# A change to a kernel

A Trainium2 kernel in Tile. Each change is traced through the code before it is run; then its result is given, and at the end why.

## The inputs

From the reference program:

~~~python
D_MODEL = 1024
BATCH = 1
SEQ = 512
DEPTH = 2
HEAD_DIM = 64
ROPE_THETA = 500000.0
ROPE_FRAC = 4
QBLK = 128
EPS = 1e-6
DIFF_HEADS = 4
DIFF_DC = HEAD_DIM // 2
DIFF_DV = HEAD_DIM
MLSTM_HEADS = 4
MLSTM_DQK = HEAD_DIM
MLSTM_DV = HEAD_DIM
MLSTM_CHUNK = 64
CONV_W = 4
SB_HEADS = 4
SB_D = HEAD_DIM
DSA_HEADS = 4
DSA_D = HEAD_DIM
IDX_HEADS = 8
IDX_D = 32
DSA_TOPK_MAX = 256
N_BRANCH = 4
BRANCH_W = 4 * HEAD_DIM
D_FF = 2816
N_IN = sum(w for _, w in IN_COLS)
kernel_name = "hybrid_gated_diff_mlstm_stickbreak_dsa"
_drawn_inputs = setup_inputs
def setup_inputs(seed: int = 0) -> dict:
    key = jax.random.key(seed)
    ks = jax.random.split(key, 24)
    nrm = lambda k, shape, s: jax.random.normal(k, shape, jnp.float32) * s
    gain = lambda k, shape: 1.0 + 0.01 * jax.random.normal(k, shape, jnp.float32)
    ml_w = 2 * MLSTM_HEADS * MLSTM_DQK
    i_bias = nrm(ks[10], (DEPTH, MLSTM_HEADS), 0.1)
    f_bias = jnp.linspace(3.0, 6.0, MLSTM_HEADS)[None, :] + nrm(ks[11], (DEPTH, MLSTM_HEADS), 0.1)
    positions = (jnp.arange(SEQ, dtype=jnp.int32)[None, :]
                 + jax.random.randint(ks[1], (BATCH, 1), 0, 1024, dtype=jnp.int32))
    return {
        "x": nrm(ks[0], (BATCH, SEQ, D_MODEL), 1.0),
        "positions": positions,
        "ffn1_norm": gain(ks[2], (DEPTH, D_MODEL)),
        "ffn1_w_gu": nrm(ks[3], (DEPTH, D_MODEL, 2 * D_FF), D_MODEL ** -0.5),
        "ffn1_w_down": nrm(ks[4], (DEPTH, D_FF, D_MODEL), D_FF ** -0.5),
        "mix_norm": gain(ks[5], (DEPTH, D_MODEL)),
        "w_in": nrm(ks[6], (DEPTH, D_MODEL, N_IN), D_MODEL ** -0.5),
        "diff_qk_norm": gain(ks[7], (DEPTH, 2, DIFF_DC)),
        "diff_lambda": nrm(ks[8], (DEPTH, 4, DIFF_DC), 0.1),
        "diff_head_norm": gain(ks[9], (DEPTH, DIFF_DV)),
        "ml_conv_w": nrm(ks[12], (DEPTH, CONV_W, ml_w), CONV_W ** -0.5),
        "ml_conv_b": nrm(ks[13], (DEPTH, ml_w), 0.01),
        "ml_gate_bias": jnp.stack([i_bias, f_bias], axis=1),
        "ml_head_norm": gain(ks[14], (DEPTH, MLSTM_DV)),
        "dsa_qk_norm": gain(ks[15], (DEPTH, 2, DSA_D)),
        "w_branch": nrm(ks[16], (DEPTH, N_BRANCH, BRANCH_W, D_MODEL), BRANCH_W ** -0.5),
        "w_out": nrm(ks[17], (DEPTH, D_MODEL, D_MODEL), D_MODEL ** -0.5),
        "ffn2_norm": gain(ks[18], (DEPTH, D_MODEL)),
        "ffn2_w_gu": nrm(ks[19], (DEPTH, D_MODEL, 2 * D_FF), D_MODEL ** -0.5),
        "ffn2_w_down": nrm(ks[20], (DEPTH, D_FF, D_MODEL), D_FF ** -0.5),
    }
def setup_inputs(seed=0):
    import zlib
    import numpy as np
    out = dict(_drawn_inputs(seed))
    spreads = {}
    factors = {'ffn1_norm': 6.032,
     'mix_norm': 3.633,
     'diff_qk_norm': 8.0,
     'diff_head_norm': 36.435,
     'ml_conv_b': 47.793,
     'ml_head_norm': 40.606,
     'dsa_qk_norm': 8.0,
     'ffn2_norm': 8.0}
    for name, (base, spread) in spreads.items():
        noise = np.random.default_rng([zlib.crc32(name.encode()), seed]).standard_normal(out[name].shape)
        drawn = base * np.exp(spread * noise) if base else spread * noise
        out[name] = __import__('jax').numpy.asarray(drawn.astype(out[name].dtype))
    for name, factor in factors.items():
        out[name] = (out[name] * factor).astype(out[name].dtype)
    return out
~~~

## The kernel

This version passes the check below. Parts that the changes do not touch are left out, as marked.

~~~python
import math
from contextlib import ExitStack, nullcontext
from types import SimpleNamespace
import concourse.bass as bass
import concourse.tile as tile
from concourse import mybir
from concourse._compat import with_exitstack
F32 = mybir.dt.float32
FR = mybir.dt.float32r
BF = mybir.dt.bfloat16
I32 = mybir.dt.int32
AF = mybir.ActivationFunctionType
OP = mybir.AluOpType
AX = mybir.AxisListType
PSUM = bass.MemoryType.PSUM
P = 128
T = 512
NT = T // P
D = 1024
KD = D // P
# ... lines 21 to 39 left out
COLS = ("inv32", "inv64", "sgn32", "sgn64", "rot32", "rot64", "nrot32", "nrot64", "eps", "half", "zero", "mone")
SB = {}
_off = 0
for _n, _w in (("n1", 8), ("nm", 8), ("n2", 8), ("dgq", 1), ("dgk", 1), ("dhg", 1), ("mhg", 1), ("sgq", 1),
               ("sgk", 1), ("cw", 16), ("cb", 4), ("gb", 8), ("lam", 128)):
# ... lines 45 to 59 stand in the diff
@with_exitstack
def trunk_kernel(ctx, tc, xT, pos, consts, small, wgu1, wdn1, wgu2, wdn2, wia, wig, wiv, wbr, wout, out,
                 depth=DEPTH, stages=("ffn1", "mix", "ffn2"), dbg=None):
    nc = tc.nc
    cpool = ctx.enter_context(tc.tile_pool(name="const", bufs=1))
    spool = ctx.enter_context(tc.tile_pool(name="split", bufs=1))
    wpool = ctx.enter_context(tc.tile_pool(name="weights", bufs=1))
    gpool = ctx.enter_context(tc.tile_pool(name="gemm", bufs=GB, space=PSUM))
    V, S, PE, G = nc.vector, nc.scalar, nc.tensor, nc.gpsimd
    def f32(ap):
        return ap.bitcast(F32)
    def split(src, hi, lo, scale=None):
        if scale is None:
            S.activation(hi, src, AF.Copy)
            V.tensor_sub(lo, src, f32(hi))
        else:
            S.activation(hi, src, AF.Copy, scale=scale)
            V.scalar_tensor_tensor(lo, src, scale, f32(hi), op0=OP.mult, op1=OP.subtract)
    clock = [0.0]
    def mm(out, a, b, start, stop):
        PE.matmul(out, a, b, start=start, stop=stop, skip_group_check=True)
        clock[0] += max(math.prod(b.shape[1:]) * (4 if b.dtype == F32 else 1), 256) / 2400
    def flip(out, a, p=0):
        n = p + a.shape[0]
        PE.transpose(out, a, C("ident")[p:n, p:n])
        clock[0] += 0.11
    def mm3(ps, ah, al, bh, bl, start, stop):
        mm(ps, ah, bh, start, False)
        mm(ps, ah, bl, False, False)
        mm(ps, al, bh, False, stop)
    def weights(src, n):
        parts = []
        with tc.high_priority(offset=WPRI):
            raw = wpool.tile([P, 1024], F32, name="w_raw", bufs=RAW)
            nc.sync.dma_start(raw[:, :n], src)
            for c in range(0, n, 512):
                e = min(c + 512, n)
                hi = wpool.tile([P, 512], FR, name="w_hi", bufs=WBUFS)
                lo = wpool.tile([P, 512], FR, name="w_lo", bufs=WBUFS)
                S.activation(hi[:, :e - c], raw[:, c:e], AF.Copy)
                V.tensor_sub(lo[:, :e - c], raw[:, c:e], f32(hi[:, :e - c]))
                parts.append((hi, lo))
        def get(c, n=P):
            hi, lo = parts[c // 512]
            return hi[:, c % 512:c % 512 + n], lo[:, c % 512:c % 512 + n]
        return get
# ... lines 106 to 112 left out
    for l in range(depth):
        t = cpool.tile([P, NSMALL], F32, name=f"small{l}")
        nc.sync.dma_start(t, small[l])
        sms.append(t)
# ... lines 117 to 119 left out
    def col(name):
        o = CB["cols"][0] + COLS.index(name)
# ... lines 122 to 131 left out
    def open_sums():
        sums["pool"] = ExitStack()
        p = sums["pool"].enter_context(tc.tile_pool(name="sums", bufs=1, side="right", reuse_waits="tile"))
        sums["sum"], sums["tmp"] = [p.tile([P, T], F32, name=f"rsum{i}") for i in range(2)]
    def epilogue(i, gain):
        S.activation(xh[i], x[i], AF.Copy, scale=gain)
        V.scalar_tensor_tensor(xl[i], x[i], gain, f32(xh[i]), op0=OP.mult, op1=OP.subtract)
        S.activation(sums["tmp" if i else "sum"], x[i], AF.Square)
        if i:
            G.tensor_add(sums["sum"], sums["sum"], sums["tmp"])
    def rsqrt_columns(ps, n, v, y, t):
        V.tensor_scalar(v, ps[:, :n], EPS, None, op0=OP.add)
# ... lines 144 to 150 left out
        ps = psum()
# ... lines 152 to 157 left out
        ps = psum()
        for i in range(NT):
            PE.transpose(ps[:, i * P:(i + 1) * P], r[:, i * P:(i + 1) * P], C("ident"))
        S.activation(r, ps, AF.Copy, scale=-1 / 8192)
# ... lines 162 to 167 left out
    def ffn(l, wgu, wdn, next_gain, last, spill):
        with tc.tile_pool(name="ffn", bufs=1, reuse_waits="tile") as fp, tc.tile_pool(name="ffn_ps", bufs=1, space=PSUM, reuse_waits="tile") as pp:
# ... lines 170 to 172 left out
            def gu_mm(ps, w, k, start, stop):
                mm3(ps, *w(k * P), xh[k], xl[k], start, stop)
            for pi, (j0, j1) in enumerate(FPARTS):
# ... lines 176 to 178 left out
                for j in range(j0, j1):
                    wg, wu = gu_tile(j, 0), gu_tile(j, 1)
                    pg = gpool.tile([P, T], F32, name="g")
# ... lines 182 to 198 left out
                    hh = fp.tile([P, T], FR, name=f"hh{j - j0}")
                    hl = fp.tile([P, T], FR, name=f"hl{j - j0}")
                    split(u, hh, hl)
                    hid[j] = (hh, hl)
                n = j1 - j0
                for i in range(KD):
                    w = weights(wdn[l, i, :, j0 * P:j1 * P], n * P)
                    ps = pp.tile([P, T], F32, name="d", bufs=2)
                    for k in range(n):
                        mm3(ps, *w(k * P), *hid[j0 + k], k == 0, k == n - 1)
                    V.scalar_tensor_tensor(x[i], ps, 0.5, x[i], op0=OP.mult, op1=OP.add)
# ... lines 210 to 216 left out
    def rotary(rp):
# ... lines 218 to 221 left out
        for d in (32, 64):
            ang = rp.tile([P, T], F32, name="ang", bufs=2)
            V.tensor_scalar(ang, pf, col(f"inv{d}"), None, op0=OP.mult)
            k = rp.tile([P, T], F32, name="k", bufs=2)
            V.tensor_scalar(k, ang, 1.0 / (2.0 * math.pi), ROUND, op0=OP.mult, op1=OP.add)
            V.tensor_scalar(k, k, -ROUND, None, op0=OP.add)
            for part in TWO_PI:
                V.scalar_tensor_tensor(ang, k, -part, ang, op0=OP.mult, op1=OP.add)
            V.tensor_scalar(ang, ang, -math.pi, math.pi, op0=OP.max, op1=OP.min)
            V.tensor_scalar(k, ang, math.pi / 2, -2 * math.pi, op0=OP.is_gt, op1=OP.mult)
            V.scalar_tensor_tensor(k, ang, math.pi / 2, k, op0=OP.add, op1=OP.add)
# ... lines 233 to 237 left out
            V.tensor_scalar(s, s, col(f"sgn{d}"), None, op0=OP.mult)
            V.tensor_scalar(c, c, col(f"rot{d}"), col(f"nrot{d}"), op0=OP.mult, op1=OP.add)
            cos[d], sin[d] = c, s
    cos, sin = {}, {}
    def mix(l, xpool, gain, next_gain, last):
        yp = tc.tile_pool(name="y", bufs=1, reuse_waits="tile")
        with yp as yp:
            y = [yp.tile([P, T], F32, name=f"y{i}") for i in range(KD)]
            with tc.tile_pool(name="mix_ps", bufs=1, space=PSUM, reuse_waits="tile") as pp:
                def psT():
                    return pp.tile([P, T], F32, name="T", bufs=TB)
                for c in range(0, 4, 2):
                    ws = [weights(wia[l, c + i], 1024) for i in range(2)]
                    pss = [gpool.tile([P, T], F32, name="g") for i in range(2)]
                    for k in range(KD):
                        for w, ps in zip(ws, pss):
                            mm3(ps, *w(k * P), xh[k], xl[k], k == 0, k == KD - 1)
                        if c:
                            normalize(k, y[4 + k % 4], gain(k), r)
# ... lines 257 to 263 stand in the diff
                with tc.tile_pool(name="mix", bufs=1, reuse_waits="tile") as mp:
                    mixers(l, y, mp, pp, psT)
            open_sums()
            xpool = resident()
            with tc.tile_pool(name="yo", bufs=1, reuse_waits="tile") as op_:
# ... lines 269 to 273 left out
                for i in range(KD):
                    w = weights(wout[l, i], 1024)
                    ps = gpool.tile([P, T], F32, name="g")
                    for k in range(KD):
                        mm3(ps, *w(k * P), yh[k], yl[k], k == 0, k == KD - 1)
# ... lines 279 to 284 left out
    def mixers(l, y, mp, pp, psT):
        lam_init = 0.8 - 0.6 * math.exp(-0.3 * l)
        def tmp(name="tmp", bufs=TMPS, dt=F32, n=T):
            return mp.tile([P, n], dt, name=name, bufs=bufs)
# ... lines 289 to 291 left out
            return pp.tile([P, T], F32, name="S", bufs=SB_)
        def psA():
            return pp.tile([P, T], F32, name="A", bufs=AB)
        def rows(ap, b, w=64):
            return ap[b * w:(b + 1) * w]
        def blk(i, n=P):
            return slice(i * P, i * P + n)
        tasks, units, done, unit = [], [], {}, [None]
        live = {"z": 0, "a": 0, "o": 0, "ot": 0, "norm": 0}
        def spawn(gen, key=None):
            tasks.append(SimpleNamespace(due=clock[0], cond=None, gen=gen, key=key))
        def resume(task):
# ... lines 304 to 306 left out
            except StopIteration as e:
                tasks.remove(task)
                if task.key:
                    done[task.key] = e.value
# ... lines 311 to 313 left out
            else:
                task.due = clock[0] + w
        def fill():
            if unit[0] is None:
                u = next((u for u in units if all(n in done for n in u.needs) and (not u.z or live["z"] < 3)), None)
                if u is None:
                    return False
                units.remove(u)
                live["z"] += u.z
# ... lines 323 to 326 left out
        def run():
            while tasks or units or unit[0]:
                able = [t for t in tasks if t.cond is None or t.cond()]
                due = [t for t in able if t.due <= clock[0]]
# ... lines 331 to 334 left out
        def get(key):
            yield lambda: key in done
            return done[key]
        def need(name):
            for u in units:
                if u.name == name:
                    units.remove(u)
                    units.insert(0, u)
# ... lines 343 to 349 stand in the diff
        def proj_steps(w, ps):
            for k in range(KD):
                mm3(ps, *w(k * P), xh[k], xl[k], k == 0, k == KD - 1)
                if k < KD - 1:
                    yield
        def proj_unit(name, scale=1.0, dst=None, after=None, func=None):
            w = weights(wia[l, AI[name]], 1024)
            ps = gpool.tile([P, T], F32, name="g")
            yield from proj_steps(w, ps)
            z = tmp("z", 3) if dst is None else dst
            func = func or (lambda z, ps: S.activation(z, ps, AF.Copy, scale=scale))
            with tc.high_priority(offset=EVPRI):
# ... lines 362 to 364 left out
            if after:
                spawn(after(z), name)
            else:
                done[name] = z
        def push_proj(name, needs=(), dst=None, **kw):
            push(name, proj_unit(name, dst=dst, **kw), needs, int(dst is None))
        def v_unit(name):
            g = V_GROUPS.index(name)
            vl = mp.tile([P, NT, 256], FR, name="vl", bufs=2)
            if name == "f":
                vt = mp.tile([P, NT, 256], FR, name="vf")
                vh = vt.rearrange("p t (h c) -> p t h c", h=4)
            else:
                vt = mp.tile([P, NT, 4, 128], FR, name="vh")
                vh = vt[:, :, :, :64]
            if name == "m":
                V.tensor_scalar(vt[:, :, :, 64:].rearrange("p t h c -> p (t h) c"),
                                f32(onesr[:, :64])[:, None, :].to_broadcast([P, 16, 64]), 1.0, None, op0=OP.mult)
            pss = [gpool.tile([P, T], F32, name="g") for i in range(2)]
            for c in range(2):
                w = weights(wiv[l, g, :, c * 1024:(c + 1) * 1024], 1024)
                for kk in range(4):
                    k = 4 * c + kk
                    hi, lo = w(kk * 256, 256)
                    for t in range(NT):
                        o = pss[t // 2][:, 256 * (t % 2):256 * (t % 2) + 256]
                        mm(o, xh[k][:, blk(t)], hi, k == 0 and t % 2 == 0, False)
                        mm(o, xh[k][:, blk(t)], lo, False, False)
                        mm(o, xl[k][:, blk(t)], hi, False, k == KD - 1)
                    if k < KD - 1:
                        yield
            with tc.high_priority(offset=EVPRI):
                for i in range(2):
                    t2 = slice(2 * i, 2 * i + 2)
# ... lines 399 to 429 stand in the diff
            t, nh = tmp()[:n], n // w
            S.activation(t, z, AF.Square)
            yield NORM_US
            ps = psT()
            for i in range(NT):
                mm(ps[:, i * nh:(i + 1) * nh], t[:, blk(i)], C(f"bo{w}")[:n, :n:w], i == 0, True)
            v, u, r = [mp.tile([P, NT * nh], F32, name="hn" + i, bufs=2) for i in "vur"]
            rsqrt_columns(ps, NT * nh, v, r, u)
            e = tmp()
            spread(e[:, :NT * n].rearrange("p (t f) -> p t f", f=w), r[:, :, None], w)
            yield SPREAD_US
            ps = psT()
            for i in range(NT):
                flip(ps[:n, blk(i)], e[:, i * n:(i + 1) * n])
            V.scalar_tensor_tensor(z, z, g[:n], ps[:n], op0=OP.mult, op1=OP.mult)
            live["norm"] -= 1
        def rope(z, d, n=P):
            t, half = tmp()[:n], d // 8
            V.stream_shuffle(t, z, [i + half if i < half else i - half if i < 2 * half else i for i in range(32)])
            G.tensor_mul(z, z, cos[d][:n])
            V.tensor_mul(t, t, sin[d][:n])
            V.tensor_add(z, z, t)
            return z
        def norm_rope(w, g):
            def after(z):
                yield from head_norm(z, w, g)
                return rope(z, w)
            return after
        def hilo(z):
            h, lo = stk(), stk()
            split(z, h, lo)
            return h, lo
        def stack(h, lo, b, order):
            st = stk()
            for i, part in enumerate(order):
                nc.sync.dma_start(f32(st[32 * i:32 * i + 32, :]), f32((h, lo)[part][32 * b:32 * b + 32, :]))
            return st
        def halves(*names):
            parts = []
            for n in names:
# ... lines 470 to 476 stand in the diff
            return z
        def silu_conv(ti):
            def func(c, ps):
                z = tmp()
                S.activation(z, ps, AF.Copy)
                def rest():
                    V.tensor_scalar(c, z, sm(l, "cw", 4 * ti + 3), sm(l, "cb", ti), op0=OP.mult, op1=OP.add)
                    for s in range(1, 4):
                        V.scalar_tensor_tensor(c[:, s:], z[:, :T - s], sm(l, "cw", 4 * ti + 3 - s), c[:, s:],
                                               op0=OP.mult, op1=OP.add)
                    tanh_half(z, c)
                    V.scalar_tensor_tensor(c, z, 1.0, c, op0=OP.add, op1=OP.mult)
                return rest
            return func
        def exps(ps, n):
            mx = mp.tile([P, 2], F32, name="mx", bufs=4)
            V.reduce_max(mx[:, 0:1], ps[:, :n], axis=AX.X, negate=True)
            p = tmp("p", 3)
            S.activation(p[:, :n], ps[:, :n], AF.Exp, bias=mx[:, 0:1], accum_out=mx[:, 1:2])
            V.reciprocal(mx[:, 1:2], mx[:, 1:2])
            return p, mx[:, 1:2]
        def aoff(t):
            return P * t * (t + 1) // 2
        def new_a():
            yield from take("a", 2)
            return mp.tile([P, 1280], F32, name="a", bufs=2)
        weighing = []
        def weigh(a, vh, vl, h, finish):
            me = object()
            weighing.append(me)
            parts = {}
            def turn(j):
                n = T - j * P
                pt = psT()
                for t in range(j, NT):
                    flip(pt[:, blk(t - j)], a[:, aoff(t) + j * P:aoff(t) + j * P + P])
                ah, al = tmp("rh", 2, FR), tmp("rl", 2, FR)
                split(pt[:, :n], ah[:, :n], al[:, :n])
                parts[j] = ah[:, :n], al[:, :n]
            def add(j):
                mm3(acc[:64, j * P:], vh[:, j, h], vl[:, j, 64 * h:64 * h + 64], *parts[j], j == 0, True)
            yield LAST_US
            yield lambda: weighing[0] is me
            turn(0)
            yield WEIGH_US
            acc = psA()
            add(0)
            turn(1)
            yield WEIGH_US
            add(1)
            turn(2)
            turn(3)
            live["a"] -= 1
            yield WEIGH_US
            add(2)
            add(3)
            finish(acc[:64])
            weighing.pop(0)
        def output(name, pr, ot, scale=None):
            yield from take("o", 2)
            oo = tmp("oh", 2, FR), tmp("ol", 2, FR)
            split(ot, *oo, scale)
            live["ot"] -= 1
            dbg and dbg(nc, name, pr, oo)
            outs = done.setdefault("outs_" + name, [])
            outs.append(oo)
            if len(outs) == 2:
                done["o_" + name] = outs
# ... lines 545 to 555 stand in the diff
            gains[n] = mp.tile([P, 1], F32, name=n)
            V.tensor_scalar(gains[n], sm(l, n), -s / 8192, None, op0=OP.mult)
        def sparse_kv(z):
            yield 1.5
            ps = psT()
            for t in range(NT):
                flip(ps[:, t * 64:t * 64 + 64], z[64:, blk(t)], 64)
            vh, vl = [mp.tile([P, NT, 64], FR, name="dv" + n) for n in "hl"]
            split(ps[:, :256].rearrange("p (t c) -> p t c", t=NT), vh, vl)
            yield from head_norm(z[:64], 64, gains["sgk"], 64)
            k = rope(z[:64], 64, 64)
            kh, kl = stk(), stk()
            for i in (0, 64):
                S.activation(kh[i:i + 64], k, AF.Copy)
# ... lines 570 to 592 stand in the diff
        push_proj("mo1", ("ml1",), func=tanh_half)
# ... lines 594 to 623 stand in the diff
                    ps = psS()
                    mm(ps[:, :n], sts[h][:96, blk(t)], kst[:96, :n], True, True)
                    w = misc[:, t, h:h + 1]
                    e = tmp()
                    S.activation(e[:, :n], ps[:, :n], AF.Relu)
                    if h == 0:
                        V.tensor_scalar(s, e[:, :n], w, None, op0=OP.mult)
# ... lines 631 to 637 stand in the diff
                s = sc[:, soff[t]:soff[t] + n]
                G.affine_select(s[:, t * P:], s[:, t * P:], pattern=[[-1, P]], base=0, channel_multiplier=1,
                                compare_op=OP.is_ge, fill=CAUSAL)
                m8 = mp.tile([P, 8], F32, name="m8", bufs=2)
                for i in range(16):
                    V.max(out=m8, in_=s)
                    V.match_replace(out=s, in_to_replace=m8, in_values=s, imm_value=TAKEN)
                    yield SELECT_US
                V.tensor_scalar(mask[:, soff[t]:soff[t] + n], s, TAKEN, NEG, op0=OP.not_equal, op1=OP.mult)
# ... lines 647 to 652 left out
        def gating():
            gi = mp.tile([P, NT, 8], F32, name="gi")
            V.tensor_tensor(gi, misc[:, :, 8:16], sm(l, "gb")[:, None, :].to_broadcast([P, NT, 8]), op=OP.add)
# ... lines 656 to 659 left out
            S.activation(e4, e4, AF.Tanh, scale=0.5)
            S.activation(e4, e4, AF.Ln, bias=col("half"), scale=0.5)
            V.scalar_tensor_tensor(lf, gf, 0.0, e4, op0=OP.min, op1=OP.add)
            yield 6.0
            ps = psT()
            mm(ps[:, :16], C("cum"), lf.rearrange("p t h -> p (t h)"), True, True)
            V.tensor_copy(ab[:, 1], ps[:, :16].rearrange("p (t h) -> p t h", t=NT))
# ... lines 667 to 680 stand in the diff
                V.tensor_tensor_scan(mrow[:, blk(t)], arow[0][:, blk(t)], arow[0][:, blk(t)], carry[:, t:t + 1],
                                     op0=OP.max, op1=OP.max)
                if t + 1 < NT:
                    e = (t + 1) * P
                    V.tensor_add(carry[:, t + 1:t + 2], mrow[:, e - 1:e], arow[1][:, e - 1:e])
                yield GATE_US
            for i in (0, 64):
                V.tensor_scalar(mst[i:i + 32, :T], f32(selr[0:32]), 0.0, None, op0=OP.mult)
                V.tensor_scalar(mst[i:i + 32, T:], f32(selr[0:32, :P]), 0.0, None, op0=OP.mult)
                yield GATE_US
            dec = mp.tile([4, 4], F32, name="dec")
            for j in range(NT):
                nm = tmp()[:4]
                for t in range(j, NT):
                    o = nm[:, blk(t - j)]
                    if t == j:
                        V.tensor_scalar(o, mrow[:, blk(t)], -1.0, None, op0=OP.mult)
                    else:
                        tot = arow[1][:, t * P - 1:t * P]
# ... lines 700 to 703 left out
                        V.tensor_scalar(o, mrow[:, blk(t)], -1.0, dec[:, j:j + 1], op0=OP.mult, op1=OP.add)
                i, c = mrows(j)
                split(nm[:, :T - j * P], mst[i:i + 4, c], mst[i + 32:i + 36, c])
                yield GATE_US
            V.tensor_add(mrow, mrow, arow[1])
            S.activation(mrow, mrow, AF.Exp, scale=-1.0)
            V.tensor_scalar(est[0:32], f32(selr[0:32]), 0.0, None, op0=OP.mult)
            split(mrow, est[0:4], est[32:36])
        def stick_breaking():
            spawn(halves("sq0", "sk0"), "sb0")
            svh, svl = yield from need("vs")
            for pr in range(2):
# ... lines 716 to 722 stand in the diff
                        ps = psS()
                        mm3(ps[:, :n], rows(qh, hh)[:, blk(t)], rows(ql, hh)[:, blk(t)], rows(kh, hh)[:, :n],
                            rows(kl, hh)[:, :n], True, True)
                        mm(ps[:, blk(t)], identb, mstrict, False, True)
                        th = tmp("p", 3)
                        tanh_half(th[:, :n], ps[:, :n])
                        b = tmp()
                        V.memset(b[:, n - 1:n], 1.0)
                        S.activation(b[:, :n - 1], th[:, 1:n], AF.Identity, bias=col("half"), scale=-0.5)
                        back = b[:, :n - 1][:, ::-1]
                        V.tensor_tensor_scan(back, back, back, 1.0, op0=OP.mult, op1=OP.bypass)
                        V.scalar_tensor_tensor(a[:, aoff(t):aoff(t) + n], th[:, :n], 1.0, b[:, :n], op0=OP.add,
                                               op1=OP.mult)
                        yield SB_US
                    if hh == 0:
                        ot = yield from new_ot()
                    spawn(weigh(a, svh, svl, 2 * pr + hh, two_heads("sb", pr, hh, ot, 0.5)))
        def two_heads(name, pr, hh, ot, scale=None):
            def finish(acc):
                S.activation(rows(ot, hh), acc, AF.Copy)
                if hh:
                    spawn(output(name, pr, ot, scale))
            return finish
        def stacks(h):
            pr, hh = divmod(h, 2)
            if hh == 0:
                done[f"fk{pr}s"] = yield from halves(f"fq{pr}", f"fk{pr}")
                done[f"diff{pr}"] = True
            q, k = done[f"fk{pr}s"]
            qs = [stack(*q, 2 * hh + c, (0, 0, 1)) for c in range(2)]
            ks = [stack(*k, 2 * hh + c, (0, 1, 0)) for c in range(2)]
            yield STACK_US
            return qs, ks
        def differential():
# ... lines 757 to 764 left out
            V.tensor_scalar(lamt[:, 2:3], lamt[:, 2:3], -lam_init, None, op0=OP.add)
            fvh, fvl = yield from need("vf")
            for h in range(4):
                pr, hh = divmod(h, 2)
                qs, ks = yield from get(f"stk{h}")
                spawn(*((stacks(h + 1), f"stk{h + 1}") if h < 3 else (halves("mq0", "mk0"), "ml0")))
                a = yield from new_a()
                for t in range(NT):
                    n = P * (t + 1)
                    es = []
                    for c in range(2):
                        ps = psS()
                        mm(ps[:, :n], qs[c][:96, blk(t)], ks[c][:96, :n], True, True)
                        mm(ps[:, blk(t)], identb, mqk, False, True)
                        es.append(exps(ps, n))
                    (p0, r0), (p1, r1) = es
                    V.tensor_scalar(r1, r1, lamt[:, 2:3], None, op0=OP.mult)
                    at = a[:, aoff(t):aoff(t) + n]
                    S.activation(at, p0[:, :n], AF.Copy, scale=r0)
                    V.scalar_tensor_tensor(at, p1[:, :n], r1, at, op0=OP.mult, op1=OP.add)
                    yield DIFF_US
                if hh == 0:
                    ot = yield from new_ot()
                spawn(weigh(a, fvh, fvl, h, diff_heads(pr, hh, ot)))
        def diff_heads(pr, hh, ot):
            def rest():
                yield from head_norm(ot, 64, gains["dhg"])
                yield from output("diff", pr, ot)
            def finish(acc):
                S.activation(rows(ot, hh), acc, AF.Copy)
                if hh:
                    spawn(rest())
            return finish
        def mlstm():
            yield from get("gated")
            mvh, mvl = yield from need("vm")
            yield lambda: not weighing
            for h in range(4):
                pr, hh = divmod(h, 2)
                if hh == 0:
                    (qh, ql), (kh, kl) = yield from get(f"ml{pr}")
                    ot = yield from new_ot()
                    den = tmp("p", 3)
                elif pr == 0:
                    spawn(halves("mq1", "mk1"), "ml1")
                acc = psA()
                last = None
                for j in range(NT):
# ... lines 813 to 815 left out
                    mm(pm[:, :n], selr[i:i + 36, blk(h)], mst[i:i + 36, c], True, True)
                    mm(pm[:, :P], identb, mkq, False, True)
                    dw = tmp()
                    S.activation(dw[:, :n], pm[:, :n], AF.Exp, bias=ab[:, 0, j, h:h + 1])
                    ps = psS()
                    mm3(ps[:, :n], rows(kh, hh)[:, blk(j)], rows(kl, hh)[:, blk(j)], rows(qh, hh)[:, j * P:],
                        rows(ql, hh)[:, j * P:], True, True)
                    V.scalar_tensor_tensor(dw[:, :n], ps[:, :n], 0.03125, dw[:, :n], op0=OP.mult, op1=OP.mult)
                    if last:
                        ml_add(acc, mvh, mvl, h, *last)
                    last = j, tmp("rh", 2, FR), tmp("rl", 2, FR)
# ... lines 827 to 829 left out
                S.activation(rows(ot, hh), acc[:64], AF.Copy)
                S.activation(rows(den, hh), acc[64:], AF.Abs)
                if hh:
                    spawn(ml_rest(pr, ot, den), f"mlo{pr}")
            yield from get("mlo0")
        def ml_add(acc, vh, vl, h, j, ah, al):
            n = T - j * P
            mm(acc[:, j * P:], vh[:, j, h], ah[:, :n], j == 0, False)
# ... lines 838 to 849 stand in the diff
            live["z"] -= 1
            yield from output("ml", pr, ot)
        def sparse():
            kh, kl, dvh, dvl = yield from need("kv")
            spawn(halves("dq0"), "dsa0")
            yield from get("selected")
            for h in range(4):
                pr, hh = divmod(h, 2)
                if hh == 0:
                    ((qh, ql),) = yield from get(f"dsa{pr}")
                elif pr == 0:
                    spawn(halves("dq1"), "dsa1")
                a = yield from new_a()
                for t in range(NT):
                    n = P * (t + 1)
                    ps = psS()
                    mm3(ps[:, :n], rows(qh, hh)[:, blk(t)], rows(ql, hh)[:, blk(t)], rows(kh, hh)[:, :n],
                        rows(kl, hh)[:, :n], True, False)
                    mm(ps[:, :n], identb, mqk if t == 0 else mask[:, soff[t]:soff[t] + n], False, True)
                    p, rs = exps(ps, n)
                    S.activation(a[:, aoff(t):aoff(t) + n], p[:, :n], AF.Copy, scale=rs)
                    yield DSA_US
                if hh == 0:
# ... lines 873 to 884 stand in the diff
    identb, mqk, mkq, mstrict = [cpool.tile([P, P], BF, name=n) for n in ("identb", "mqk", "mkq", "mstrict")]
    onesr = cpool.tile([P, P], FR, name="onesr")
    selr, selpr = cpool.tile([100, 512], FR, name="selr"), cpool.tile([36, 256], FR, name="selpr")
    def setup():
        with tc.tile_pool(name="rot", bufs=1, reuse_waits="tile") as rp:
# ... lines 890 to 895 left out
            for dst, src in ((mqk, "m_qk"), (mkq, "m_kq"), (mstrict, "m_strict"), (onesr, "ones")):
                V.tensor_copy(dst, M(src))
# ... lines 898 to 911 left out
    for si, (l, st) in enumerate(seq):
# ... lines 913 to 923 left out
def pack_consts():
# ... lines 925 to 950 left out
    for d in (32, 64):
        half = d // 8
        m = i % d
        inv = np.asarray(INV[half], f)
        cols[:, COLS.index(f"inv{d}")] = np.where(m < 2 * half, inv[m % half], 0.0)
        cols[:, COLS.index(f"sgn{d}")] = np.where(m < half, -1.0, np.where(m < 2 * half, 1.0, 0.0))
        cols[:, COLS.index(f"rot{d}")] = m < 2 * half
        cols[:, COLS.index(f"nrot{d}")] = m >= 2 * half
    cols[:, COLS.index("eps")] = EPS
    cols[:, COLS.index("half")] = 0.5
    cols[:, COLS.index("mone")] = -1.0
# ... lines 962 to 1014 left out
    out["wig"] = ktiles(cols["gates"])
# ... lines 1016 to 1025 left out
def kernel(**inputs):
# ... lines 1027 to 1031 left out
    arrays, args = {}, []
    for name in _ORDER:
        arr = packed[name]
        arrays[f"in_{name}_dram"] = arr
        args.append(nc.dram_tensor(f"in_{name}_dram", arr.shape, mybir.dt.from_np(arr.dtype),
                                   kind="ExternalInput").ap())
    args.append(nc.dram_tensor("out_0_dram", (D, T), F32, kind="ExternalOutput").ap())
# ... lines 1039 to 1042 left out
~~~

## The check

Each version is built for the chip and then run in the instruction-level simulator with its race detector on. The run must end, and the outputs must be finite and agree with the reference within bounds. A version can fail by a data race, a semaphore race, a deadlock, NaN or inf, wrong values, a read of memory that it has not written, or a refusal by the build. The simulator fills memory that was never written with NaN and refuses most reads of bytes that still belong to an earlier tile. Tile gives a tile its slot at its first write; tiles of one tag take their slots in the order in which the code first writes them, while other ready work may be reordered; a deadlock over slots is found when the kernel is built.

## Change 1, to the kernel above

~~~diff
--- before.py
+++ after.py
@@ -45,15 +45,17 @@
     SB[_n] = (_off, _w)
     _off += _w
 NSMALL = _off
-A_TILES = ("iq0", "ki", "iq1", "sq0", "fq0", "fq1", "fk0", "fk1", "dq0", "dq1", "kv", "sq1", "sk0", "sk1",
+A_TILES = ("sq0", "sk0", "sq1", "sk1", "ki", "iq0", "iq1", "fq0", "fk0", "fq1", "fk1", "dq0", "dq1", "kv",
            "mq0", "mq1", "mk0", "mk1", "mo0", "mo1")
 AI = {n: i for i, n in enumerate(A_TILES)}
 V_GROUPS = ("f", "s", "m")
 IDX_US, SB_US, DIFF_US, ML_US, DSA_US = 1.0, 3.0, 3.5, 4.5, 3.5
-FIRST_US, LAST_US, WEIGH_US, NORM_US, SPREAD_US, STACK_US, GATE_US, SELECT_US = 8.0, 4.5, 3.0, 2.5, 4.0, 4.0, 2.5, 3.5
-MANUAL = 1
+FIRST_US, LAST_US, WEIGH_US, NORM_US, SPREAD_US, STACK_US, GATE_US, SELECT_US = 8.0, 4.5, 3.0, 2.5, 8.0, 4.0, 2.5, 4.0
+MANUAL = 0
 WPRI = 400
 EVPRI = 3000
+HALF_US = 5.0
+DEN_US, REST_US = 2.5, 5.0
 WBUFS, RAW, TMPS, STK = 5, 2, 4, 12
 GB, SB_, TB, AB = 3, 2, 2, 1
 BRANCH = {"diff": 0, "ml": 1, "sb": 2, "dsa": 3}
@@ -257,7 +259,7 @@
                         elif k == 3:
                             r = rms_rows(psT)
                     for i in range(c, c + 2):
-                        V.scalar_tensor_tensor(y[i], pss[i - c], 0.125 if A_TILES[i] == "sq0" else 1.0, r, op0=OP.mult,
+                        V.scalar_tensor_tensor(y[i], pss[i - c], 0.125 if A_TILES[i] in ("sq0", "sq1") else 1.0, r, op0=OP.mult,
                                                op1=OP.mult)
                 xpool.close()
                 sums["pool"].close()
@@ -343,7 +345,7 @@
                     break
             return (yield from get(name))
         def take(what, n):
-            yield lambda: live[what] < n
+            yield lambda: live[what] <= n - 1
             live[what] += 1
         def push(name, gen, needs=(), z=0):
             units.append(SimpleNamespace(name=name, gen=gen, needs=needs, z=z))
@@ -399,31 +401,33 @@
                     split(pss[i].rearrange("p (t h c) -> p t h c", t=2, h=4), vh[:, t2],
                           vl[:, t2].rearrange("p t (h c) -> p t h c", h=4))
             done["v" + name] = vt if name == "m" else vh, vl
-        started, branch_weights = [], {}
-        def branch_unit(name, i):
+        started = []
+        def branch_unit(name, pair):
             b = BRANCH[name]
-            half, n = divmod(i, 4)
-            w = weights(wig[l, b * KD + i], 1024)
-            ps = gpool.tile([P, T], F32, name="g")
-            yield from proj_steps(w, ps)
-            g = tmp("gate", 2)
-            with tc.high_priority(offset=EVPRI):
-                tanh_half(g, ps)
-            if n % 2 == 0:
-                branch_weights[name] = weights(wbr[l, b, half, :, 512 * (n // 2):512 * (n // 2) + 512], 512)
-            yield
-            ps = gpool.tile([P, T], F32, name="g")
-            for k in range(2):
-                mm3(ps, *branch_weights[name]((2 * (n % 2) + k) * P), *done["o_" + name][k], k == 0, k == 1)
-            with tc.high_priority(offset=EVPRI):
-                V.scalar_tensor_tensor(g if i in started else y[i], g, 1.0, ps, op0=OP.add, op1=OP.mult)
-                if i in started:
-                    G.tensor_add(y[i], y[i], g)
-            started.append(i)
-            if i == KD - 1:
-                live["o"] -= 2
-        def push_branch(name, i0, i1, *needs):
-            for i in range(i0, i1):
+            for i in (2 * pair, 2 * pair + 1):
+                half, n = divmod(i, 4)
+                w = weights(wig[l, b * KD + i], 1024)
+                ps = gpool.tile([P, T], F32, name="g")
+                yield from proj_steps(w, ps)
+                g = tmp("gate", 2)
+                with tc.high_priority(offset=EVPRI):
+                    tanh_half(g, ps)
+                if n % 2 == 0:
+                    bw = weights(wbr[l, b, half, :, 512 * (n // 2):512 * (n // 2) + 512], 512)
+                yield
+                ps = gpool.tile([P, T], F32, name="g")
+                for k in range(2):
+                    mm3(ps, *bw((2 * (n % 2) + k) * P), *done["o_" + name][k], k == 0, k == 1)
+                with tc.high_priority(offset=EVPRI):
+                    V.scalar_tensor_tensor(g if i in started else y[i], g, 1.0, ps, op0=OP.add, op1=OP.mult)
+                    if i in started:
+                        G.tensor_add(y[i], y[i], g)
+                started.append(i)
+                if i % 2 == 0:
+                    yield
+            live["o"] -= 0.5
+        def push_branch(name, pairs, *needs):
+            for i in pairs:
                 push(f"{name}{i}", branch_unit(name, i), ("o_" + name, *needs))
         def head_norm(z, w, g, n=P):
             yield from take("norm", 2)
@@ -470,7 +474,7 @@
                 parts.append(hilo((yield from need(n))))
                 if n not in own:
                     live["z"] -= 1
-            yield 2.0
+            yield HALF_US
             return parts
         def tanh_half(z, src):
             S.activation(z, src, AF.Tanh, scale=0.5)
@@ -545,11 +549,9 @@
         def new_ot():
             yield from take("ot", 2)
             return tmp("ot", 2)
-        rope(y[1][:32], 32, 32)
-        rope(y[0], 32)
-        rope(y[2], 32)
-        own = {"sq0", "fq0", "fk0", "fq1", "fk1"}
-        done["sq0"] = y[3]
+        own = {"sq0", "sk0", "sq1", "sk1", "fq0"}
+        for i, n in enumerate(A_TILES[:4]):
+            done[n] = y[i]
         gains = {}
         for n, s in (("dgq", 32 ** -0.5), ("dgk", 1.0), ("sgq", 0.125), ("sgk", 1.0), ("dhg", 1.0 - lam_init),
                      ("mhg", 0.5)):
@@ -570,23 +572,25 @@
                 V.tensor_sub(kl[i:i + 64], k, f32(kh[:64]))
             live["z"] -= 1
             return kh, kl, vh[:, :, None, :], vl
+        def turned(z, n=P):
+            return rope(z[:n], 32, n)
+            yield
         diff_q, diff_k = norm_rope(32, gains["dgq"]), norm_rope(32, gains["dgk"])
-        push_proj("sk0")
         push("vs", v_unit("s"))
-        push_proj("sq1", scale=0.125)
-        push_proj("sk1")
-        push_proj("fq0", dst=y[4], after=diff_q)
-        push_proj("fk0", dst=y[5], after=diff_k)
+        push_proj("ki", dst=y[4], after=lambda z: turned(z, 32))
+        push_proj("iq0", dst=y[5], after=turned)
+        push_proj("iq1", dst=y[6], after=turned)
+        push_proj("fq0", dst=y[7], after=diff_q)
         push("vf", v_unit("f"))
-        push_branch("sb", 0, 3, "gated")
-        push_proj("fq1", dst=y[6], after=diff_q)
-        push_proj("fk1", dst=y[7], after=diff_k)
-        push_branch("sb", 3, 6, "gated", "diff0")
-        push_branch("sb", 6, KD, "gated", "diff1")
+        for n, f in (("fk0", diff_k), ("fq1", diff_q), ("fk1", diff_k)):
+            push_proj(n, after=f)
+        push_branch("sb", (0, 1))
+        push_branch("sb", (2,), "gated")
+        push_branch("sb", (3,), "gated", "diff0")
         push_proj("mq0", func=silu_conv(0))
         push_proj("mk0", func=silu_conv(2))
         push("vm", v_unit("m"), ("o_sb",))
-        push_branch("diff", 0, 4)
+        push_branch("diff", (0, 1))
         push_proj("mq1", func=silu_conv(1))
         push_proj("mk1", func=silu_conv(3))
         push_proj("mo0", ("ml0",), func=tanh_half)
@@ -594,30 +598,37 @@
         push_proj("kv", ("ml1",), after=sparse_kv)
         push_proj("dq0", ("ml1",), after=norm_rope(64, gains["sgq"]))
         push_proj("dq1", ("ml1",), after=norm_rope(64, gains["sgq"]))
-        push_branch("diff", 4, KD)
-        push_branch("ml", 0, KD)
-        push_branch("dsa", 0, KD)
+        push_branch("diff", (2, 3))
+        push_branch("ml", range(4))
+        push_branch("dsa", range(4))
         sc = mp.tile([P, 1152], F32, name="scores")
         mask = mp.tile([P, 1152], BF, name="mask")
         misc = mp.tile([P, NT, 16], F32, name="misc")
         soff = (0, 0, 256, 640)
-        def index():
-            zki = y[1][:32]
+        def index_parts():
+            zki = yield from need("ki")
             kst = stk()
             for i in (0, 64):
                 S.activation(kst[i:i + 32], zki, AF.Copy)
             V.tensor_sub(kst[32:64], zki, f32(kst[:32]))
-            parts = [hilo(y[0]), hilo(y[2])]
+            parts = []
+            for n in ("iq0", "iq1"):
+                parts.append(hilo((yield from need(n))))
             sts = [stack(*parts[h // 4], h % 4, (0, 0, 1)) for h in range(2)]
             yield FIRST_US
             ps = psT()
             for t in range(NT):
-                flip(ps[:, blk(t)], y[1][:, blk(t)])
+                flip(ps[:, blk(t)], y[4][:, blk(t)])
             V.tensor_copy(misc, ps.rearrange("p (t c) -> p t c", t=NT)[:, :, 32:48])
             spawn(gating(), "gated")
+            return kst, parts, sts
+        def index():
+            kst, parts, sts = yield from get("index_parts")
             for h in range(8):
                 if h + 2 < 8:
                     sts.append(stack(*parts[(h + 2) // 4], (h + 2) % 4, (0, 0, 1)))
+                if h == 6:
+                    spawn(stacks(0), "stk0")
                 for t in range(1, NT):
                     n = P * (t + 1)
                     s = sc[:, soff[t]:soff[t] + n]
@@ -631,7 +642,6 @@
                     else:
                         V.scalar_tensor_tensor(s, e[:, :n], w, s, op0=OP.mult, op1=OP.add)
                     yield IDX_US
-            spawn(select(), "selected")
         def select():
             for t in range(1, NT):
                 n = P * (t + 1)
@@ -667,14 +677,14 @@
             V.tensor_sub(ab[:, 0], gi[:, :, 0:4], ab[:, 1])
             yield lambda: "index" in done
             yield GATE_US
-            arow = [y[0][:4], y[1][:4]]
+            arow = [y[4][:4], y[5][:4]]
             for i in range(2):
                 ps = psT()
                 for t in range(NT):
                     flip(ps[:4, blk(t)], ab[:, i, t])
                 V.tensor_copy(arow[i], ps[:4])
                 yield GATE_US
-            mrow = y[2][:4]
+            mrow = y[6][:4]
             carry = mp.tile([4, 4], F32, name="carry")
             V.memset(carry[:, 0:1], 0.0)
             for t in range(NT):
@@ -716,7 +726,7 @@
                 (qh, ql), (kh, kl) = yield from get(f"sb{pr}")
                 for hh in range(2):
                     if hh:
-                        spawn(*((stacks(0), "stk0") if pr else (halves("sq1", "sk1"), "sb1")))
+                        spawn(*((index_parts(), "index_parts") if pr else (halves("sq1", "sk1"), "sb1")))
                     a = yield from new_a()
                     for t in range(NT):
                         n = P * (t + 1)
@@ -838,12 +848,13 @@
             mm(acc[:, j * P:], vh[:, j, h], al[:, :n], False, False)
             mm(acc[:64, j * P:], vl[:, j, 64 * h:64 * h + 64], ah[:, :n], False, True)
         def ml_rest(pr, ot, den):
-            yield NORM_US
+            yield DEN_US
             ps = psT()
             mm(ps, selpr[:36, blk(pr)], est, True, True)
             V.tensor_tensor(den, ps, den, op=OP.max)
             V.reciprocal(den, den)
             V.tensor_mul(ot, ot, den)
+            yield REST_US
             yield from head_norm(ot, 64, gains["mhg"])
             zo = yield from need(f"mo{pr}")
             V.scalar_tensor_tensor(ot, zo, 1.0, ot, op0=OP.add, op1=OP.mult)
@@ -873,12 +884,20 @@
                     ot = yield from new_ot()
                 spawn(weigh(a, dvh, dvl, 0, two_heads("dsa", pr, hh, ot)))
         def heads():
+            T0=clock[0]
+            def pr(n): print("PHASE",n,round(clock[0]-T0,1),"units",[u.name for u in units])
+            yield from stick_breaking()
+            pr("sb")
             yield from index()
             done["index"] = True
-            yield from stick_breaking()
+            pr("index")
+            spawn(select(), "selected")
             yield from differential()
+            pr("diff")
             yield from mlstm()
+            pr("ml")
             yield from sparse()
+            pr("dsa")
         with tc.manual_schedule(engines={mybir.EngineType.PE}) if MANUAL else nullcontext():
             spawn(heads())
             run()
~~~

### Trace

1. Inventory in diff order.
   - `A_TILES` order changes. Delay constants change, and `MANUAL` becomes 0.
   - The `mix` scale 0.125 now also covers `"sq1"`.
   - `take` tests `<= n - 1`.
   - `branch_unit` handles a pair of output tiles and returns `live["o"]` in steps of 0.5.
   - `halves` yields `HALF_US`.
   - `own` and the `done` entries change; the early ropes go.
   - `turned` is new. The unit list moves ki, iq0, iq1, fq0 to y[4..7] and fk0, fq1, fk1 to tag `z` (3 slots).
   - `index` splits into `index_parts` and `index`. `stacks(0)` is spawned at h == 6. `select` is spawned from `heads`.
   - `gating` rows move to y[4], y[5], y[6].
   - `ml_rest` gets two delays. `heads` runs stick-breaking first and prints.

2. First four tiles. The `mix` loop runs c = 0, 2 and fills y[0..3] from `wia[l, c + i]`, now sq0, sk0, sq1, sk1. The factor 0.125 falls on i = 0 and i = 2, where sq1 formerly got it through `scale=0.125`. `done[n] = y[i]` for `A_TILES[:4]` matches. The packing of `wia` is left out; `proj_unit` indexes it by `AI[name]`, built from the same tuple.

3. Who writes y[4..7] before the new reads? `normalize(k, y[4 + k % 4], ...)` uses them earlier as scratch. The units then evacuate ki, iq0, iq1, fq0 with `dst=`. `turned` is a generator because of its unreachable `yield`; its StopIteration value is `rope(z[:n], 32, n)`, and `done[task.key] = e.value` stores it. ki comes back as y[4][:32], the shape of the old `y[1][:32]`. `index_parts` obtains ki, iq0 and iq1 through `need`, so `flip(..., y[4][:, blk(t)])` follows the write of all 128 rows.

4. Does a branch overwrite a live y?
   - sb pairs 0 and 1 write y[0..3] and require `o_sb`, hence both `halves` calls are over; gating no longer uses y[0..2].
   - Pair 2 writes y[4], y[5] and needs `gated`. Gating waits for `"index" in done` and ends after its last use of `arow`.
   - Pair 3 writes y[6], y[7] and needs `gated` and `diff0`, the latter set after fq0 has been split.
   
   Each old reader therefore precedes the writer in program order, and Tile keeps that dependency.

5. Branch arithmetic. For pair 1, i = 2, 3 give half 0, n = 2, 3, `bw` columns 512:1024 and slices k = 0..3. For pair 2, i = 4 gives half 1, n = 0. The weight parts are 2 + 1 + 2 = 5, equal to `WBUFS`, with `bw` live across the second `wig` load. One unit runs at a time, so no foreign weight tile comes between.

6. `z` accounting. fk0, fq1, fk1 are now z units and are missing from `own`, so `halves` decrements for each. They precede mq0 in the list and need nothing, so they take all three places. `stacks(0)` frees one, which mq0 may take; `stacks(2)` frees two, enough for mk0. The `ml0` halves then free mq0 and mk0 for mq1, mk1 and mo0. No ring appears.

7. `stk`, 12 slots. At `index_parts`, sb0's four are finished in program order. Live are sb1's 4, kst 1, parts 4 and two stacks: 11. In `index` sb1 is gone, leaving kst, the parts and about three stacks. At h == 6 the parts have had their last read at h == 5, so kst, two stacks, 4 halves and 4 stacks make 11. In `differential` at h = 0 the pair, stk0 and stk1 make 12. A strict ring would make the 21st allocation (sts[7]) meet kst. A `TilePool` takes from a free pool, though, and the passing code likewise made 13 allocations there with kst first, so no ring order applies.

8. Fractional `live["o"]`. After sb it is 2; pairs 0 and 1 bring it to 1. `take("o", 2)` then admits the first diff output while sb pairs 2 and 3 still read both sb `oh` tiles. Is that an overwrite or a deadlock? The third `oh` needs a slot whose last reader may be emitted later. Tile delays the write until that release, so nothing is overwritten. The deadlock question needs sb pairs 2 and 3 to depend on that third `oh`.

9. Following it: only the diff branch reads the third `oh`, and it needs `o_diff`, whose second output waits for `live["o"]` to fall again, after all sb pairs. The sb pairs use tags `g`, `gate`, `w_*` and y, none held by the blocked split. The blocked split holds a diff `ot`, which would delay only the mLSTM `ot`. With `MANUAL = 0` the PE order is free, so the pairs can go ahead. Likewise for the ml output against diff pairs 2 and 3: those are ready as soon as `o_diff` exists, and any z work ahead of them does not consume the ml `oh`. The remaining danger is a long delay of those pairs until dsa work queues in the same tags; the printed clock does not show such a run, but the exact schedule cannot be formed.

10. `MANUAL = 0` and PSUM bits. `first_mm` clears a whole bank's bits per quadrant, states the Trainium skill on PSUM. In `v_unit`, t = 0 starts the bank and t = 1 uses start False. Could the scheduler put t = 1 first? The tile's first write in the code is the t = 0 start, and the writes to each half-bank share the same inputs. `weigh` and `ml_add` later writes overlap the first in columns, so they are ordered by data. `head_norm` opens with i == 0, also the first write of its tile.

11. Longer delays. `SPREAD_US` holds `e` longer, but `take("norm", 2)` bounds this to two of four `tmp` slots. `den` is consumed before `REST_US`; two dens leave one of three `p` slots for `sparse`, whose `p` does not span a yield. `psA` stays serial through `weighing`, and `mlstm` waits for `not weighing`.

12. `heads` prints `u.name`, which every unit has. `select` keeps the key `"selected"`, and `differential` gets `"stk0"` from the new spawn. `sc` is complete before `select` starts. No operand changes memory space.

13. Weighing. No certain fault was found. The riskiest new access is the early `oh` write admitted by `live["o"] -= 0.5`; Tile's slot wait protects the data, and the `("o_" + name, *needs)` requirement keeps its consumers behind the old readers. A slot deadlock is the leading residual risk; a pass is the forecast.

Verdict before the run: it passes the check (chance of passing: 77 in 100).

### Result

The version deadlocked.

~~~text
DeadlockException: Deadlock detected!
Tile A_5617 (needed by I-5618, InstMatmult from kernel.py::82) is waiting for a slot of tag 'A' (without tag= or offset=, a tile's tag is its name) of pool 'mix_ps' (bufs=1); all of that tag's slots are held by A_5494.
Tile rh_5642 (needed by I-5644, InstActivation from kernel.py::75) is waiting for a slot of tag 'rh' (without tag= or offset=, a tile's tag is its name) of pool 'mix' (bufs=2); all of that tag's slots are held by rh_5583, rh_5625.
Tile S_5839 (needed by I-5840, InstMatmult from kernel.py::82) is waiting for a slot of tag 'S' (without tag= or offset=, a tile's tag is its name) of pool 'mix_ps' (bufs=2); all of that tag's slots are held by S_5775, S_5780.
Tile w_hi_6095 (needed by I-6097, InstActivation from kernel.py::101) is waiting for a slot of tag 'w_hi' (without tag= or offset=, a tile's tag is its name) of pool 'weights' (bufs=5); all of that tag's slots are held by w_hi_5945, w_hi_5962, w_hi_5966, w_hi_6027, w_hi_6031.
Tile g_5970 (needed by I-5971, InstMatmult from kernel.py::82) is waiting for a slot of tag 'g' (without tag= or offset=, a tile's tag is its name) of pool 'gemm' (bufs=3); all of that tag's slots are held by g_5718, g_5818, g_5949.
Tile w_raw_6215 (needed by I-6216, InstDMACopy from kernel.py::96) is waiting for a slot of tag 'w_raw' (without tag= or offset=, a tile's tag is its name) of pool 'weights' (bufs=2); all of that tag's slots are held by w_raw_6093, w_raw_6125.
If the tiles on a line above must be live at the same time, raise bufs= for their tag or give some of them another tag.
  line 1058, in kernel: with tile.TileContext(nc) as tc:
~~~

## Trying a fix

The first two lines close a ring. `A_5617` is first written by the instruction right after its creation, as only `weigh` does with `acc = psA()` and `add(0)`. It waits for `A_5494`, which fits an accumulator of `mlstm`. That one still needs `rh_5642`, while `rh_5583` and `rh_5625`, from `turn(0)` and `turn(1)`, wait for the adds into `A_5617`. So step 11 errs: `weighing.append(me)` runs at the generator's first resume, not at `spawn`. After `differential` spawns its last `weigh`, `mlstm` can find `weighing` empty and pass its test. The reordered work and new delays likely exposed this, by having `"gated"` and `"vm"` ready and the previous weighing over; the choice of task is left out. The other four lines are backlog. A repair can register each weighing when it is created. Doing so in `weigh` covers all three callers and keeps their order.

~~~diff
--- before.py
+++ after.py
@@ -506,7 +506,9 @@
             return mp.tile([P, 1280], F32, name="a", bufs=2)
         weighing = []
-        def weigh(a, vh, vl, h, finish):
+        def weigh(*args):
             me = object()
             weighing.append(me)
+            return weigh_steps(me, *args)
+        def weigh_steps(me, a, vh, vl, h, finish):
             parts = {}
             def turn(j):
~~~

Each `weigh` call now enters `weighing` before `mlstm` can test it, so `mlstm` takes its first `A` tile only after the last differential `finish`, and the `rh` ring cannot form. No tile or byte is added. The later start shifts the emitted order. The main remaining risk is the half-step release of `live["o"]`, which admits a third `oh` while two are still read and may hide a second deadlock. Chance of passing: 70 in 100.

The patched version passed the check.

The pass bears out that registering each weighing at the call removes the deadlock. It does not show which tasks owned the printed tiles, and the patched version was not run on a chip. The patch cures the fault for the check and keeps the whole change. It gives up only the overlap of `mlstm` with a pending weighing. The picking of the next task, on which the cause leans, is in left-out lines, as the try says.

## Why change 1 failed

The deciding rule is the builder's: the check states that tiles of one tag are first written in the order of the code, and a held slot comes free only after its tile's last use. A ring of such waits over two tags cannot be ordered. Before the change nothing printed closed the gap between `spawn` and the first resume either; presumably the timing of the tasks kept `mlstm` and the last weighing apart.

On a chip. The build stops while the instructions are being ordered, so no program exists and nothing reaches a chip.

The trace in hindsight. Step 11 went wrong: "`psA` stays serial through `weighing`, and `mlstm` waits for `not weighing`." It assumed that a spawned weighing is already in the list. `weighing[0] is me` orders weighings only against each other; `mlstm` never joins the list. Moved phases and changed delays were the cue to ask whether that gap could be hit.

Steps 8, 9 and 13 put the slot risk on the early `oh` write admitted by `live["o"] -= 0.5`. No `oh` tile is in the message, and the patched version keeps that line and passes.

One reason given in step 10 proves nothing: sharing inputs does not order a matmul on other columns after the one with `start`. The patched version keeps this, and no run shows a fault from it.

To carry over. When a change moves phases or delays of generator tasks that share the slots of a tag, check that a guard list is filled when the task is created and not at its first resume. Then walk the slot cycle for the case where the guarded phase starts inside that gap.
